# A change to a kernel

A Trainium2 kernel in Tile. Each change is traced through the code before it is run; then its result is given, and at the end why.

## The inputs

From the reference program:

~~~python
D_MODEL = 1024
BATCH = 1
SEQ = 1024
DEPTH = 1
GRID_W = 64
CTX_LEN = 256
D_MIX = D_MODEL
D_SSM = D_MIX // 2
SSM_HEADDIM = 64
SSM_HEADS = D_SSM // SSM_HEADDIM
SSM_STATE = 128
SSM_GROUPS = 2
SSM_CONV = 5
SSD_CHUNK = 128
XBC_DIM = D_SSM + 2 * SSM_GROUPS * SSM_STATE
D_CONV = D_MIX - D_SSM
CONV_WIDTH = 31
IN_COLS = D_SSM + XBC_DIM + 2 * SSM_HEADS + 2 * D_CONV
PEER_HEADS = 8
PEER_KEY_DIM = 256
N_KEYS = 128
N_EXPERTS = N_KEYS * N_KEYS
PEER_TOPK = 16
PEER_BLOCK = 128
EPS = 1e-6
kernel_name = "hymba_ssd_conformer_peer_dit_layer"
_first_inputs = setup_inputs
~~~

The reference program's inputs, by name, type and shape:

~~~text
x: float32 [1, 1024, 1024]
c: float32 [1, 1024]
ctx: float32 [1, 256, 1024]
c_ctx: float32 [1024]
ada_w: float32 [1, 1024, 6144]
ada_b: float32 [1, 6144]
norm1_w: float32 [1, 1024]
norm2_w: float32 [1, 1024]
w_in: float32 [1, 1024, 2576]
ssm_conv_w: float32 [1, 5, 1024]
ssm_conv_b: float32 [1, 1024]
ssm_dt_bias: float32 [1, 2, 8]
ssm_a_log: float32 [1, 2, 8]
ssm_d: float32 [1, 8]
ssm_norm_w: float32 [1, 512]
cfm_conv_w: float32 [1, 31, 512]
cfm_conv_b: float32 [1, 512]
cfm_ln_w: float32 [1, 512]
cfm_ln_b: float32 [1, 512]
w_out: float32 [1, 1024, 1024]
peer_wq: float32 [1, 1024, 2048]
peer_subkeys: float32 [1, 8, 2, 128, 128]
peer_u: float32 [1, 16384, 1024]
peer_v: float32 [1, 16384, 1024]
final_norm_w: float32 [1024]
~~~

## The kernel

This version passes the check below. Parts that the changes do not touch are left out, as marked.

~~~python
import math
from contextlib import ExitStack
import concourse.bass as bass
import concourse.tile as tile
from concourse import mybir
from concourse._compat import with_exitstack
F32 = mybir.dt.float32
F32R = mybir.dt.float32r
BF16 = mybir.dt.bfloat16
I32 = mybir.dt.int32
U32 = mybir.dt.uint32
AF = mybir.ActivationFunctionType
OP = mybir.AluOpType
PSUM = bass.MemoryType.PSUM
DRAM = bass.MemoryType.DRAM
P = 128
D = 1024
KD = D // P
T = 1024
NT = T // P
TC = 256
NTC = TC // P
TA = T + TC
NZ = NT + NTC
GW = 64
ROWS = T // GW
NH = 8
# ... lines 28 to 30 left out
NEXP = 16384
TOPK = 16
EPS = 1e-6
NEG = -3.0e38
# ... lines 35 to 44 stand in the diff
def mm3(nc, out, a, b, n, start=True, stop=True):
    for t, (i, j) in enumerate(((1, 0), (0, 1), (0, 0))):
        for k in range(n):
            nc.tensor.matmul(out, a(k)[i], b(k)[j], start=start and t == 0 and k == 0,
                             stop=stop and t == 2 and k == n - 1)
@with_exitstack
def layer_kernel(ctx, tc, A, dbg=None):
# ... lines 52 to 54 left out
    glob = ctx.enter_context(tc.tile_pool(name="glob", bufs=1))
    small = ctx.enter_context(tc.tile_pool(name="small", bufs=2))
    dram = ctx.enter_context(tc.tile_pool(name="dram", bufs=1, space=DRAM))
    cst = glob.tile([P, 5, P], F32, name="cst")
    nc.sync.dma_start(cst, A["consts"])
# ... lines 60 to 65 stand in the diff
        v = small.tile(shape, F32, name=name + "v")
        s = small.tile(shape, F32, name=name + "s")
        nc.vector.tensor_scalar(v, src, scale, EPS, op0=OP.mult, op1=OP.add)
        nc.scalar.activation(s, v, AF.Sqrt)
        nc.vector.reciprocal(s, s)
        q = small.tile(shape, F32, name=name + "q")
        nc.vector.tensor_tensor(q, s, s, op=OP.mult)
        nc.vector.tensor_tensor(q, q, v, op=OP.mult)
        nc.vector.tensor_scalar(q, q, -0.5, 1.5, op0=OP.mult, op1=OP.add)
        nc.vector.tensor_tensor(dst, q, s, op=OP.mult)
    s2c = glob.tile([P, KD], F32, name="s2c")
    b2c = glob.tile([P, KD], F32, name="b2c")
    n2c = glob.tile([P, KD], F32, name="n2c")
    adab = glob.tile([P, 48], F32, name="adab")
    sc = glob.tile([P, KD, 2], F32, name="sc")
# ... lines 81 to 88 stand in the diff
    cfm = mixp.tile([P, 4, T], F32, name="cfm")
    zs = mixp.tile([P, 4, T], F32, name="zs")
    xsT = mixp.tile([P, 4, TA + 4], F32, name="xsT")
    bc_st = ExitStack()
# ... lines 93 to 96 left out
    gater = mixp.tile([P, D], F32, name="gater")
# ... lines 98 to 102 left out
    lpr = bc_st.enter_context(tc.tile_pool(name="lpr", bufs=2))
    psL = bc_st.enter_context(tc.tile_pool(name="psL", bufs=1, space=PSUM))
    ada = A["ada_w"].rearrange("(k p) n -> p k n", p=P)
    inp = ExitStack()
    psA = inp.enter_context(tc.tile_pool(name="psA", bufs=3, space=PSUM))
# ... lines 108 to 113 left out
    def load(n):
        if n < len(order):
            WT[n] = wp.tile([P, KD, P], F32, name="w", bufs=1)
            nc.sync.dma_start(WT[n], A["w_in_t"][order[n]])
    def split(n):
        if n < len(order):
            w = WT[n]
            WT[n] = wp.tile([P, KD, P], F32R, name="wh"), wp.tile([P, KD, P], F32R, name="wl")
            hi_lo(nc, *WT[n], w, nc.gpsimd)
    def modulate(j):
        sl = slice(T, TA) if j else slice(0, T)
        for k in range(KD):
            src = xc[:, k] if j else xk[k]
# ... lines 127 to 131 left out
    with ExitStack() as st:
# ... lines 133 to 143 left out
        rawp = st.enter_context(tc.tile_pool(name="rawp", bufs=1, side="right"))
        raw = []
        for j in range(8):
            raw.append(rawp.tile([P, KD, 256], F32, name=f"raw{j}"))
# ... lines 148 to 160 left out
        def rows(pm, js):
# ... lines 162 to 164 left out
        def columns(j2, pm):
            rw = lpr.tile([P, KD, P], F32, name="ld")[:2].rearrange("p k n -> p (k n)")
            pT = psB.tile([P, KD, 2], F32, name="pm")
            for j in range(2):
                sl = slice(j * 512, j * 512 + 512)
# ... lines 170 to 174 left out
        pm = psA.tile([2, D], F32, name="pa")
# ... lines 176 to 187 left out
        pm = psA.tile([2, D], F32, name="pa")
        rows(pm, (4, 5))
        prb = psA.tile([P, T], F32, name="pa")
# ... lines 191 to 225 left out
    def modulation():
        nc.sync.dma_start(gater, A["ada_b"][2048:3072].partition_broadcast(P))
        last = []
        def spread(j, wa):
            row, k = j // KD, j % KD
# ... lines 231 to 235 left out
            else:
                nc.vector.scalar_tensor_tensor(wa, pr, 1.0, ident, op0=OP.mult, op1=OP.mult,
                                               accum_out=(b2c if row == 1 else s2c)[:, k:k + 1])
# ... lines 239 to 284 left out
    with ExitStack() as st:
# ... lines 286 to 301 left out
        def project(n, ctx_too):
            wh, wl = WT.pop(n)
            out = psA.tile([P, T], F32, name="pa")
            for half in range(2):
                sl = slice(half * 512, half * 512 + 512)
# ... lines 307 to 310 left out
            sl = slice(T, TA)
            mm3(nc, out_c, lambda k: (wh[:, k], wl[:, k]), lambda k: (h1h[:, k, sl], h1l[:, k, sl]), KD)
            return out, out_c
        def conv31(i, uf):
            u, acc = uf.rearrange("p (r c) -> p r c", c=GW), cfm[:, i].rearrange("p (r c) -> p r c", c=GW)
            half = K31 // 2
            n = GW if i < 2 else ROWS
            for o in range(-half, half + 1):
                if o == 0 or abs(o) >= n:
                    continue
                dst, src = slice(max(0, -o), n - max(0, o)), slice(max(0, o), n + min(0, o))
# ... lines 322 to 332 left out
        def layer_norm():
            yield -1
            pmn = psA.tile([P, T], F32, name="pa")
            for i in range(4):
                for half in range(2):
                    sl = slice(half * 512, half * 512 + 512)
                    nc.tensor.matmul(pmn[:, sl], ones, cfm[:, i, sl], start=i == 0, stop=i == 3)
            yield -1
            pvr = psA.tile([P, T], F32, name="pa")
            for i in range(4):
# ... lines 343 to 346 left out
                for half in range(2):
                    sl = slice(half * 512, half * 512 + 512)
# ... lines 349 to 402 left out
        for n, c in enumerate(order):
# ... lines 404 to 426 left out
            elif c == 20:
                dtT = cp.tile([P, TA], F32, name="t")[:16]
                nc.scalar.activation(dtT[:, :T], p[:16], AF.Copy)
                nc.scalar.activation(dtT[:, T:], pc[:16], AF.Copy)
# ... lines 431 to 433 left out
                queue.append(time_steps(pdt))
                next(queue[-1])
            else:
# ... lines 437 to 443 left out
                nc.scalar.activation(xp[:, 2:T + 2], p, AF.Copy)
                if i < 6:
                    nc.scalar.activation(xp[:, T + 6:T + 6 + TC], pc, AF.Copy)
                nc.scalar.activation(dst, xp[:, 2:2 + m], AF.Copy, scale=cw5[:, i, 2:3])
                queue.insert(min(1, len(queue)), conv5(i, xp, dst, m))
        for q in queue:
            for _ in q:
                pass
# ... lines 452 to 457 left out
        dbg("xsT", xsT)
        dbg("bcT", BT)
        dbg("cT", CT)
# ... lines 461 to 466 stand in the diff
    h2p = sel.enter_context(tc.tile_pool(name="h2p", bufs=1, side="right"))
    h2T = h2p.tile([P, KD, T], F32, name="h2T")
    y = xsT[:, :, :T]
    keys = key_products()
    def step_keys(n):
        for _ in range(n):
            next(keys, None)
    def cols(z):
        return slice(z * P, z * P + P) if z < NT else slice(T + 4 + (z - NT) * P, T + 4 + (z - NT) * P + P)
    with ExitStack() as st:
        s1p = st.enter_context(tc.tile_pool(name="s1p", bufs=1))
        s2p = st.enter_context(tc.tile_pool(name="s2p", bufs=2))
        psS = st.enter_context(tc.tile_pool(name="psS", bufs=2, space=PSUM))
        psG = st.enter_context(tc.tile_pool(name="psG", bufs=1, space=PSUM))
        xn, bn, C, E = {}, {}, {}, {}
        def natural(z):
            ctxz = z >= NT
            xn[z] = (s2p if ctxz else s1p).tile([P, 512], F32, name="xnc" if ctxz else f"xn{z}")
            bn[z] = (s2p if ctxz else s1p).tile([P, 256], F32, name="bnc" if ctxz else f"bn{z}")
            px = psG.tile([P, 4, P], F32, name="pdg")
            for i in range(4):
                nc.tensor.transpose(px[:, i], xsT[:, i, cols(z)], ident)
            nc.scalar.activation(xn[z], px.rearrange("p a b -> p (a b)"), AF.Copy)
            pb = psG.tile([P, 2, P], F32, name="pcb")
            for g in range(2):
                nc.tensor.transpose(pb[:, g], BT[:, g, cols(z)], ident)
            nc.scalar.activation(bn[z], pb.rearrange("p a b -> p (a b)"), AF.Copy)
            if not ctxz:
                nc.gpsimd.tensor_tensor(y[:, :, cols(z)], y[:, :, cols(z)], dcol[:, :, None].to_broadcast([P, 4, P]), op=OP.mult)
        def weigh(z, d):
            xw = s2p.tile([P, NH, HD], F32, name="xw")
# ... lines 498 to 500 left out
        def state(z, d, h, xw):
# ... lines 502 to 508 left out
            else:
                tmp = s2p.tile([P, 512], F32, name="htmp", bufs=1)
# ... lines 511 to 523 left out
        def carried(z, d, h):
            sl = slice(z * P, z * P + P)
# ... lines 526 to 581 left out
        def mask(z):
            em = C[z]
            sl = slice(z * P, z * P + P)
# ... lines 585 to 589 left out
        def within(z):
            em = C.pop(z)
            sl = slice(z * P, z * P + P)
# ... lines 593 to 627 left out
        for _ in keys:
# ... lines 629 to 631 left out
    with ExitStack() as st:
# ... lines 633 to 666 left out
        def first(z):
# ... lines 668 to 675 left out
            hi_lo(nc, cath[:, :4], catl[:, :4], g)
        def multiply(z, half, x1):
            xr, cath, catl = B[z]
            cs = slice(half * 512, half * 512 + 512)
            p = psO.tile([P, 512], F32, name="po")
            for k0 in (4, 0):
                mm3(nc, p, lambda k: (cath[:, k0 + k], catl[:, k0 + k]), lambda k: (woh[:, k0 + k, cs], wol[:, k0 + k, cs]), 4,
                    start=k0 == 4, stop=k0 == 0)
            return p
        def residual(z, half, x1, p):
            cs = slice(half * 512, half * 512 + 512)
            nc.vector.tensor_tensor(x1[:, cs], p, gater[:, cs], op=OP.mult)
            nc.vector.tensor_tensor(x1[:, cs], x1[:, cs], B[z][0][:, cs], op=OP.add)
        def norm2(z, x1):
            xr = B[z][0]
            nc.sync.dma_start(x1_dram[z * P:(z + 1) * P], x1)
            ss = op2.tile([P, 1], F32, name="ss")
            nc.scalar.activation(xr, x1, AF.Square, accum_out=ss)
            rsqrt(r2[:, z:z + 1], ss, 1.0 / D, [P, 1], "r2")
            nc.scalar.activation(xr, x1, AF.Copy, scale=r2[:, z:z + 1])
        def modulate2(z):
            xr = B.pop(z)[0]
            sl = slice(z * P, z * P + P)
            for k4 in range(2):
# ... lines 700 to 703 left out
                for a in range(4):
                    k = k4 * 4 + a
                    if k4:
# ... lines 707 to 714 stand in the diff
        scale(0)
        gated(1)
        for k in (4, 5, 6, 7, 0, 1, 2, 3):
            hi_lo(nc, woh[:, k], wol[:, k], h2T[:, k], nc.gpsimd if k % 2 else None)
# ... lines 719 to 721 left out
        for z in range(NT):
            x1 = op2.tile([P, D], F32, name="x1")
            if z + 1 < NT:
# ... lines 725 to 727 left out
            if z + 1 < NT:
                second(z + 1)
            if z + 2 < NT:
                gated(z + 2)
            p = multiply(z, 1, x1)
            if z + 2 < NT:
                squares(z + 2)
            if z + 1 < NT:
                first(z + 1)
            if z:
                modulate2(z - 1)
            residual(z, 1, x1, p)
            norm2(z, x1)
# ... lines 741 to 757 stand in the diff
        SC, fill = {}, []
# ... lines 759 to 769 stand in the diff
            ps = psQ.tile([P, 512], F32, name="pq")
            for k in range(KD):
                nc.tensor.matmul(ps, h2T[:, k, z * P:(z + 1) * P], m[:, k, hh * 512:hh * 512 + 512],
                                 start=k == 0, stop=k == KD - 1)
                if k % 2 and k < KD - 1:
                    yield
# ... lines 776 to 857 stand in the diff
            yield
            pt = psT.tile([P, 3, P], F32, name="pt")
# ... lines 860 to 866 stand in the diff
                    nc.tensor.matmul(pg[:, j], o2[:, j], o1[:, j], start=True, stop=True)
                return t4, pg
            def store(t4, pg):
                if t4 % 16 == 0:
                    stg[0] = gst.tile([P, P, P // 2], F32, name="stg")
                o = t4 % 16 * 4
# ... lines 873 to 889 stand in the diff
                    for j in range(4):
                        t = t4 * 4 + j
                        nc.scalar.activation(o1[:, j], iot, AF.Abs, bias=tr[:, 0, t:t + 1], scale=-1.0)
                    nc.scalar.activation(o1, o1, AF.Relu, bias=ones[:, 0:1], scale=-1.0)
                return t4, o1, o2
            stg = [None]
            got = [None] * 3
            for t4 in range(P // 4 + 3):
                if got[2]:
                    store(*got[2])
                got = [second(t4) if t4 < P // 4 else None, got[0] and first(*got[0]), got[1] and outer(*got[1])]
                yield
        def natural():
            for z, k4 in [(z, k4) for z in range(ND, NT) for k4 in range(2)]:
                pt = psT.tile([P, 4, P], F32, name="pt")
                for a in range(4):
                    nc.tensor.transpose(pt[:, a], h2T[:, k4 * 4 + a, z * P:(z + 1) * P], ident)
                hn = tp2.tile([P, 4, P], F32, name="o1")
                nc.scalar.activation(hn, pt, AF.Copy)
                nc.sync.dma_start(h2n_dram[(z - ND) * P:(z - ND + 1) * P, k4 * 512:k4 * 512 + 512],
                                  hn.rearrange("p k t -> p (k t)"))
                yield
# ... lines 912 to 970 stand in the diff
                    g = gp.tile([P, D], F32, name="gr")
# ... lines 972 to 992 stand in the diff
                    if e == 0:
# ... lines 994 to 1007 stand in the diff
        class In:
# ... lines 1009 to 1030 stand in the diff
                    nc.scalar.activation(ga[:, half * TH:half * TH + TH], self.pa[half], AF.Gelu)
                nc.vector.tensor_tensor(ga, ga, self.gm.rearrange("p b t -> p (b t)"), op=OP.mult)
                W[self.e] = wpl.tile([P, TD], F32R, name="wh"), wpl.tile([P, TD], F32R, name="wl")
                hi_lo(nc, *W[self.e], ga)
        class Out:
            def __init__(self, g, half, i):
                self.g, self.half, self.i, self.e = g, half, i, g * GE + i
                self.cs = slice(half * 512, half * 512 + 512)
            def load(self):
# ... lines 1040 to 1047 stand in the diff
                if i == 0:
                    Out.pv = [psV.tile([P, 512], F32, name=f"pv{t}") for t in range(ND)]
                wh, wl = W[self.e]
                for t in range(ND):
                    sl = slice(t * P, t * P + P)
# ... lines 1053 to 1083 stand in the diff
            if n + 1 < len(seq):
                seq[n + 1].split()
            x.mm()
            x.post()
        for _ in steps:
# ... lines 1089 to 1095 stand in the diff
    c = np.ascontiguousarray
    def col(a, n):
        return c(a.reshape(n, P).T)
    w_in = i["w_in"][0]
    order = np.concatenate([np.arange(0, 1536), np.arange(1552, 2576)])
    wt = np.zeros((21, P, KD, P), np.float32)
    wt[:20] = w_in[:, order].reshape(KD, P, 20, P).transpose(2, 1, 0, 3)
    wt[20, :, :, :16] = w_in[:, 1536:1552].reshape(KD, P, 16).transpose(1, 0, 2)
    tri = np.arange(P)
    consts = np.stack([np.eye(P), tri[:, None] <= tri[None], tri[:, None] >= tri[None], tri[:, None] < tri[None],
# ... lines 1106 to 1112 stand in the diff
        "norm1_w_c": col(i["norm1_w"][0], KD), "norm2_w_c": col(i["norm2_w"][0], KD), "norm2_w": i["norm2_w"][0],
        "w_in_t": wt,
        "ssm_conv_w_c": c(i["ssm_conv_w"][0].reshape(K5, 8, P).transpose(2, 1, 0)),
        "ssm_conv_b_c": col(i["ssm_conv_b"][0], 8),
        "dt_bias": c(i["ssm_dt_bias"][0].reshape(16)), "a_log": c(i["ssm_a_log"][0].reshape(16)),
        "ssm_d_c": c(np.repeat(i["ssm_d"][0], HD).reshape(4, P).T),
        "ssm_norm_w_c": col(i["ssm_norm_w"][0], 4),
        "cfm_conv_w_c": c(i["cfm_conv_w"][0].reshape(K31, 4, P).transpose(2, 1, 0)),
        "cfm_vec_c": c(np.stack([i["cfm_conv_b"][0], i["cfm_ln_w"][0], i["cfm_ln_b"][0]]).reshape(3, 4, P).transpose(2, 0, 1)),
# ... lines 1122 to 1124 left out
        "peer_u": i["peer_u"][0], "peer_ut": c(i["peer_u"][0].reshape(P, P, KD, P).transpose(0, 3, 2, 1)),
        "peer_v": i["peer_v"][0],
        "final_norm_w": i["final_norm_w"],
    }
def kernel(**inputs):
    import numpy as _np
    import concourse.bacc as _bacc
    from concourse.bass_utils import run_bass_kernel_spmd as _run
# ... lines 1133 to 1138 left out
    aps["out"] = nc.dram_tensor("out_0_dram", (T, D), F32, kind="ExternalOutput").ap()
# ... lines 1140 to 1142 left out
    return r.results[0]["out_0_dram"].reshape(1, T, D)
~~~

## The check

Each version is built for the chip and then run in the instruction-level simulator with its race detector on. The run must end, and the outputs must be finite and agree with the reference within bounds. A version can fail by a data race, a semaphore race, a deadlock, NaN or inf, wrong values, a read of memory that it has not written, or a refusal by the build. The simulator fills memory that was never written with NaN and refuses most reads of bytes that still belong to an earlier tile. Tile gives a tile its slot at its first write; tiles of one tag take their slots in the order in which the code first writes them, while other ready work may be reordered; a deadlock over slots is found when the kernel is built.

## Change 1, to the kernel above

~~~diff
--- before.py
+++ after.py
@@ -35,10 +35,16 @@
 ND = 5
 TD = ND * P
 TH = TD // 2
+NS = 7
 NGB = 5
+IN_US, OUT_US = 18, 11
 GE = 8
-STAIR = [(i, TOPK // (i + 1)) for i in range(TOPK)]
-NCAND = sum(n for _, n in STAIR)
+SUMS = [(0, 1, 0, 16), (1, 2, 0, 8), (2, 3, 0, 5), (3, 4, 0, 4), (4, 5, 0, 3), (5, 8, 0, 2), (8, 16, 0, 1)]
+UPPER = [(0, 1, 0, 8), (1, 2, 0, 4), (2, 4, 0, 2), (4, 8, 0, 1)]
+LOWER = [(0, 1, 8, 16), (1, 2, 4, 8), (2, 3, 2, 5), (3, 4, 2, 4), (4, 5, 1, 3), (5, 8, 1, 2), (8, 16, 0, 1)]
+NCAND, NUP = 50, 20
+def pairs(pieces):
+    return [(i, j) for i0, i1, j0, j1 in pieces for i in range(i0, i1) for j in range(j0, j1)]
 def hi_lo(nc, hi, lo, src, eng=None):
     nc.scalar.activation(hi, src, AF.Copy)
     (eng or nc.vector).tensor_tensor(lo, src, hi.bitcast(F32), op=OP.subtract)
@@ -60,6 +66,8 @@
     ident, upper, lower, lt_s, gt_s = (cst[:, i] for i in range(5))
     ones = glob.tile([P, P], F32, name="ones")
     nc.vector.memset(ones, 1.0)
+    iot = glob.tile([P, P], F32, name="iot")
+    nc.sync.dma_start(iot, A["iota"][:P].partition_broadcast(P))
     epsc = glob.tile([P, 1], F32, name="epsc")
     nc.vector.memset(epsc, EPS)
     def rsqrt(dst, src, scale, shape, name):
@@ -81,8 +89,8 @@
     m_dram = dram.tile([D, 2048], F32, name="m_dram")
     row_dram = dram.tile([1, D], F32, name="row_dram")
     x1_dram = dram.tile([T, D], F32, name="x1_dram")
-    h2_dram = dram.tile([P, KD, TD], F32, name="h2_dram")
     h2n_dram = dram.tile([T - TD, D], F32, name="h2n_dram")
+    sc_dram = dram.tile([NT - NS, 4, P, 512], F32, name="sc_dram")
     g_dram = dram.tile([ND, P, P, P], F32, name="g_dram")
     mix = ExitStack()
     mixp = mix.enter_context(tc.tile_pool(name="mixp", bufs=1))
@@ -461,6 +469,8 @@
     inp.close()
     tops = ctx.enter_context(tc.tile_pool(name="tops", bufs=1, side="right"))
     r2 = tops.tile([P, NT], F32, name="r2")
+    lex = tops.tile([P, NCAND], F32, name="lex")
+    nc.sync.dma_start(lex, A["iota"][P:].partition_broadcast(P))
     gates = tops.tile([P, NT - ND, P], F32, name="gates")
     idx = tops.tile([P, NT - ND, P], I32, name="idx")
     sel = ExitStack()
@@ -707,8 +717,6 @@
                         nc.vector.tensor_scalar(h2T[:, k, sl], pt[:, a], s2c[:, k:k + 1], b2c[:, k:k + 1], op0=OP.mult, op1=OP.add)
                     else:
                         nc.scalar.activation(h2T[:, k, sl], pt[:, a], AF.Identity, bias=b2c[:, k:k + 1], scale=s2c[:, k:k + 1])
-            if z < ND:
-                nc.sync.dma_start(h2_dram[:, :, sl], h2T[:, :, sl])
         gated(0)
         squares(0)
         second(0)
@@ -741,17 +749,124 @@
         modulate2(NT - 1)
     mix.close()
     dbg("h2T", h2T)
+    late = ExitStack()
+    e1 = e2 = hh2 = hl2 = None
+    U = {}
+    def load_u(e):
+        u = e2.tile([P, KD, P], F32, name="u")
+        nc.sync.dma_start(u, A["peer_ut"][e])
+        return u
+    def split_u(u):
+        uh = e2.tile([P, KD, P], F32R, name="uh")
+        ul = e2.tile([P, KD, P], F32R, name="ul")
+        hi_lo(nc, uh, ul, u, nc.gpsimd)
+        return uh, ul
+    def multiply_u(uh, ul, pa):
+        for t, (x, y) in enumerate(((uh, hl2), (ul, hh2), (uh, hh2))):
+            for half in range(2):
+                for k in range(KD):
+                    nc.tensor.matmul(pa[half], x[:, k], y[:, k, half * TH:half * TH + TH],
+                                     start=t == 0 and k == 0, stop=t == 2 and k == KD - 1)
+        return pa
+    def prepare():
+        U[0], U[1] = load_u(0), load_u(1)
+        for k in range(KD):
+            hi_lo(nc, hh2[:, k], hl2[:, k], h2T[:, k, :TD], nc.gpsimd)
+            if k in (2, 5):
+                U[k // 3] = split_u(U[k // 3])
+                U[2 + k // 3] = load_u(2 + k // 3)
+            yield
+        done[0] = multiply_u(*U.pop(0), [psA.tile([P, TH], F32, name="pa") for _ in range(2)])
+    done = {}
+    def select(z, tp, nh, scores, put):
+        def together(chains):
+            for c in zip(*chains):
+                for f in c:
+                    f()
+                yield len(c)
+        def top16(v8, i8, src, tmp):
+            return [lambda: nc.vector.max(v8[:, 0:8], src),
+                    lambda: nc.vector.max_index(i8[:, 0:8], v8[:, 0:8], src),
+                    lambda: nc.vector.match_replace(tmp, v8[:, 0:8], src, NEG),
+                    lambda: nc.vector.max(v8[:, 8:16], tmp),
+                    lambda: nc.vector.max_index(i8[:, 8:16], v8[:, 8:16], tmp)]
+        def stair(eng, src, c, pieces):
+            o = 0
+            for i0, i1, j0, j1 in pieces:
+                w, n = i1 - i0, j1 - j0
+                eng.tensor_tensor(c[:, :, o:o + w * n].rearrange("p h (a b) -> p h a b", b=n),
+                                  src[:, :, 0, i0:i1, None].to_broadcast([P, nh, w, n]),
+                                  src[:, :, 1, None, j0:j1].to_broadcast([P, nh, w, n]), op=OP.add)
+                o += w * n
+        for h0 in range(0, NH, nh):
+            v = tp.tile([P, nh, 2, TOPK], F32, name="v", bufs=1)
+            ix = tp.tile([P, nh, 2, TOPK], U32, name="ix", bufs=1)
+            for hh in range(nh // 2):
+                s = scores(z, h0 // 2 + hh)
+                for q in (0, 1):
+                    for n in together([top16(v[:, 2 * hh + q, p], ix[:, 2 * hh + q, p], s[:, 2 * q + p],
+                                             tp.tile([P, P], F32, name="scr", bufs=2)) for p in range(2)]):
+                        yield 0.2 * n
+            ixf = tp.tile([P, nh, 2, TOPK], F32, name="ixf", bufs=1)
+            nc.vector.tensor_copy(ixf, ix)
+            nc.vector.tensor_scalar(ixf[:, :, 0], ixf[:, :, 0], float(P), None, op0=OP.mult)
+            yield 0.3
+            cand = tp.tile([P, 2, nh, NCAND], F32, name="cand", bufs=1)
+            stair(nc.gpsimd, ixf, cand[:, 1], UPPER + LOWER)
+            stair(nc.vector, v, cand[:, 0], SUMS)
+            yield 1.0
+            best = tp.tile([P, nh, TOPK], F32, name="best", bufs=1)
+            pos = tp.tile([P, nh, TOPK], U32, name="pos", bufs=1)
+            posf = tp.tile([P, nh, TOPK], F32, name="posf", bufs=1)
+            ef, gt = put(z, h0)
+            pend = []
+            def place(n):
+                while len(pend) > n:
+                    q, oh = pend.pop(0)
+                    for i, o in enumerate(oh):
+                        nc.vector.tensor_reduce(ef[:, q, i * 8:i * 8 + 8], o, axis=mybir.AxisListType.X, op=OP.add)
+            for q2 in range(0, nh, 2):
+                for n in together([top16(best[:, q], pos[:, q], cand[:, 0, q], tp.tile([P, NCAND], F32, name="c2", bufs=2))
+                                   for q in (q2, q2 + 1)]):
+                    yield 0.12 * n
+                nc.vector.tensor_copy(posf[:, q2:q2 + 2], pos[:, q2:q2 + 2])
+                for q in (q2, q2 + 1):
+                    oh = tp.tile([P, 8, NUP + NCAND], F32, name="oh").rearrange("p a b -> p (a b)")
+                    oh = [o.rearrange("p (a b) -> p a b", a=8) for o in (oh[:, :8 * NUP], oh[:, 8 * NUP:])]
+                    for i, o in enumerate(oh):
+                        sh = [P, 8, NCAND if i else NUP]
+                        nc.vector.tensor_tensor(o, posf[:, q, i * 8:i * 8 + 8, None].to_broadcast(sh),
+                                                lex[:, None, :sh[2]].to_broadcast(sh), op=OP.is_equal)
+                        nc.gpsimd.tensor_tensor(o, o, cand[:, 1, q, None, :sh[2]].to_broadcast(sh), op=OP.mult)
+                    pend.append((q, oh))
+                    yield 0.7
+                    place(nh // 8)
+                    yield 0.7
+            eb = tp.tile([P, nh, TOPK], F32, name="eb", bufs=1)
+            nc.vector.tensor_tensor(eb, best, best[:, :, 0:1].to_broadcast([P, nh, TOPK]), op=OP.subtract)
+            nc.scalar.activation(eb, eb, AF.Exp)
+            yield 0.2
+            place(0)
+            yield 0.9
+            sm = tp.tile([P, nh], F32, name="sm")
+            nc.vector.tensor_reduce(sm, eb, axis=mybir.AxisListType.X, op=OP.add)
+            nc.vector.reciprocal(sm, sm)
+            nc.vector.tensor_tensor(gt, eb, sm[:, :, None].to_broadcast([P, nh, TOPK]), op=OP.mult)
+            if z >= ND:
+                nc.vector.tensor_copy(idx[:, z - ND, h0 * TOPK:(h0 + nh) * TOPK], ef.rearrange("p h k -> p (h k)"))
+            yield 0.8
+    def heads(t, h0, nh):
+        return t[:, h0 * TOPK:(h0 + nh) * TOPK].rearrange("p (h k) -> p h k", k=TOPK)
     with ExitStack() as st:
-        tp1 = st.enter_context(tc.tile_pool(name="tp1", bufs=1))
         tp2 = st.enter_context(tc.tile_pool(name="tp2", bufs=2))
         spl = st.enter_context(tc.tile_pool(name="spl", bufs=4))
         gst = st.enter_context(tc.tile_pool(name="gst", bufs=2))
-        psQ = st.enter_context(tc.tile_pool(name="psQ", bufs=3, space=PSUM))
         psT = st.enter_context(tc.tile_pool(name="psT", bufs=2, space=PSUM))
         psG = st.enter_context(tc.tile_pool(name="psG2", bufs=3, space=PSUM))
-        iot = tp1.tile([P, P], F32, name="iot")
-        nc.sync.dma_start(iot, A["iota"].partition_broadcast(P))
-        m = tp1.tile([P, KD, 2048], F32, name="m")
+        scr_st = ExitStack()
+        mp = scr_st.enter_context(tc.tile_pool(name="mp", bufs=1, side="right"))
+        psQ = scr_st.enter_context(tc.tile_pool(name="psQ", bufs=3, space=PSUM, side="right"))
+        m = mp.tile([P, KD, 2048], F32, name="m")
         for hh in range(4):
             cs = slice(hh * 512, hh * 512 + 512)
             nc.sync.dma_start(m[:, :, cs], m_dram.rearrange("(k p) n -> p k n", p=P)[:, :, cs])
@@ -759,11 +874,11 @@
         clock = [0.0, 0, 0]
         def tick(us):
             clock[0] += us
-            while clock[1] * 2.2 < clock[0]:
+            while clock[1] < clock[0]:
                 next(ahead, None)
-                clock[1] += 1
-            while clock[2] < clock[0] and (fill or clock[0] < 37):
-                clock[2] += 1.35
+                clock[1] += 1.7
+            while clock[2] < clock[0]:
+                clock[2] += 1.0
                 if fill and next(fill[0], fill) is fill:
                     fill.pop(0)
         def score(z, hh):
@@ -776,82 +891,44 @@
             yield
             SC[z, hh] = spl.tile([P, 4, P], F32, name="s")
             nc.scalar.activation(SC[z, hh].rearrange("p a b -> p (a b)"), ps, AF.Copy)
+            if z >= NS:
+                nc.sync.dma_start(sc_dram[z - NS, hh], SC.pop((z, hh)).rearrange("p a b -> p (a b)"))
         def scores():
-            for z in range(NT):
+            nonlocal e1, e2, psA, hh2, hl2
+            extra = [(z, hh) for z in range(NS, NT) for hh in range(4)]
+            for z in range(NS):
                 for hh in range(4):
+                    while len(SC) > 2:
+                        yield
                     yield from score(z, hh)
+                    if z and hh % 2 and extra:
+                        yield from score(*extra.pop(0))
+            for x in extra:
+                yield from score(*x)
+            for _ in range(2):
+                yield
+            scr_st.close()
+            e1 = late.enter_context(tc.tile_pool(name="e1", bufs=1, side="right"))
+            e2 = late.enter_context(tc.tile_pool(name="e2", bufs=2, side="right"))
+            psA = late.enter_context(tc.tile_pool(name="psE", bufs=3, space=PSUM, side="right"))
+            hh2 = e1.tile([P, KD, TD], F32R, name="hh2")
+            hl2 = e1.tile([P, KD, TD], F32R, name="hl2")
+            yield from prepare()
         ahead = scores()
-        def together(chains, us):
-            for c in zip(*chains):
-                for f in c:
-                    f()
-                tick(us)
-        def top16(v8, i8, src, tmp):
-            return [lambda: nc.vector.max(v8[:, 0:8], src),
-                    lambda: nc.vector.max_index(i8[:, 0:8], v8[:, 0:8], src),
-                    lambda: nc.vector.match_replace(tmp, v8[:, 0:8], src, NEG),
-                    lambda: nc.vector.max(v8[:, 8:16], tmp),
-                    lambda: nc.vector.max_index(i8[:, 8:16], v8[:, 8:16], tmp)]
-        def select(z):
-            v = tp2.tile([P, NH, 2, TOPK], F32, name="v", bufs=1)
-            ix = tp2.tile([P, NH, 2, TOPK], U32, name="ix", bufs=1)
-            for hh in range(4):
-                while (z, hh) not in SC:
-                    next(ahead, None)
-                s = SC.pop((z, hh))
-                for q in (0, 2):
-                    together([top16(v[:, 2 * hh + q // 2, p], ix[:, 2 * hh + q // 2, p], s[:, q + p],
-                                    tp2.tile([P, P], F32, name="scr")) for p in range(2)], 0.4)
-            ixf = tp2.tile([P, NH, 2, TOPK], F32, name="ixf", bufs=1)
-            nc.vector.tensor_copy(ixf, ix)
-            nc.vector.tensor_scalar(ixf[:, :, 0], ixf[:, :, 0], float(P), None, op0=OP.mult)
-            cand = tp2.tile([P, 2, NH, NCAND], F32, name="cand", bufs=1)
-            best = tp2.tile([P, NH, TOPK], F32, name="best", bufs=1)
-            pos = tp2.tile([P, NH, TOPK], U32, name="pos", bufs=1)
-            posf = tp2.tile([P, NH, TOPK], F32, name="posf", bufs=1)
-            ef = tp2.tile([P, NH, TOPK], F32, name="ef", bufs=3)
-            oh = {}
-            def stair(src, c):
-                o = 0
-                for i0, i1, n in [(i, i + 1, n) for i, n in STAIR if n > 2] + [(5, 8, 2), (8, 16, 1)]:
-                    w = i1 - i0
-                    nc.vector.tensor_tensor(c[:, :, o:o + w * n].rearrange("p h (a b) -> p h a b", b=n),
-                                            src[:, :, 0, i0:i1, None].to_broadcast([P, NH, w, n]),
-                                            src[:, :, 1, None, 0:n].to_broadcast([P, NH, w, n]), op=OP.add)
-                    o += w * n
-            def number(q):
-                nc.vector.tensor_reduce(ef[:, q], oh.pop(q), axis=mybir.AxisListType.X, op=OP.add)
-            stair(v, cand[:, 0])
-            stair(ixf, cand[:, 1])
-            for q2 in range(0, NH, 2):
-                together([top16(best[:, q], pos[:, q], cand[:, 0, q], tp2.tile([P, NCAND], F32, name="c2"))
-                          for q in (q2, q2 + 1)], 0.24)
-                nc.vector.tensor_copy(posf[:, q2:q2 + 2], pos[:, q2:q2 + 2])
-                for q in (q2, q2 + 1):
-                    oh[q] = tp2.tile([P, TOPK, NCAND], F32, name="oh")
-                    nc.vector.tensor_tensor(oh[q], posf[:, q, :, None].to_broadcast([P, TOPK, NCAND]),
-                                            iot[:, None, :NCAND].to_broadcast([P, TOPK, NCAND]), op=OP.is_equal)
-                    nc.gpsimd.tensor_tensor(oh[q], oh[q], cand[:, 1, q, None].to_broadcast([P, TOPK, NCAND]), op=OP.mult)
-                    tick(0.9)
-                    if q:
-                        number(q - 1)
-                        tick(0.9)
-            eb = tp2.tile([P, NH, TOPK], F32, name="eb", bufs=1)
-            nc.vector.tensor_tensor(eb, best, best[:, :, 0:1].to_broadcast([P, NH, TOPK]), op=OP.subtract)
-            nc.scalar.activation(eb, eb, AF.Exp)
-            sm = tp2.tile([P, NH], F32, name="sm")
-            nc.vector.tensor_reduce(sm, eb, axis=mybir.AxisListType.X, op=OP.add)
-            nc.vector.reciprocal(sm, sm)
-            gt = gates[:, z - ND] if z >= ND else tp2.tile([P, P], F32, name="gt", bufs=3)
-            nc.vector.tensor_tensor(gt.rearrange("p (h k) -> p h k", k=TOPK), eb,
-                                    sm[:, :, None].to_broadcast([P, NH, TOPK]), op=OP.mult)
-            number(NH - 1)
-            return ef.rearrange("p h k -> p (h k)"), gt
+        def scored(z, hh):
+            while (z, hh) not in SC:
+                next(ahead)
+            return SC.pop((z, hh))
+        EG = {}
+        def put(z, h0):
+            EG[z] = (tp2.tile([P, NH, TOPK], F32, name="ef", bufs=3),
+                     heads(gates[:, z - ND], 0, NH) if z >= ND else tp2.tile([P, NH, TOPK], F32, name="gt", bufs=3))
+            return EG[z]
         def gate_matrix(z, ef, gt):
-            ei = tp2.tile([P, P], I32, name="ei", bufs=1)
+            e2 = tp2.tile([P, 2, P], F32, name="e2", bufs=1)
+            ei = e2[:, 0].bitcast(I32)
             nc.vector.tensor_copy(ei, ef)
             nc.vector.tensor_scalar(ei, ei, P - 1, None, op0=OP.bitwise_and)
-            e2 = tp2.tile([P, 2, P], F32, name="e2", bufs=1)
             nc.vector.tensor_copy(e2[:, 1], ei)
             nc.vector.tensor_tensor(e2[:, 0], ef, e2[:, 1], op=OP.subtract)
             nc.vector.tensor_scalar(e2[:, 0], e2[:, 0], 1.0 / P, None, op0=OP.mult)
@@ -860,7 +937,9 @@
             for j, src in enumerate((e2[:, 0], e2[:, 1], gt)):
                 nc.tensor.transpose(pt[:, j], src, ident)
             tr = tp2.tile([P, 3, P], F32, name="tr", bufs=1)
+            yield
             nc.scalar.activation(tr, pt, AF.Copy)
+            yield
             def outer(t4, o1, o2):
                 pg = psG.tile([P, 4, P], F32, name="pg")
                 for j in range(4):
@@ -873,17 +952,20 @@
                 nc.scalar.activation(stg[0][:, :, o:o + 4].rearrange("p i t -> p t i"), pg, AF.Copy)
                 if t4 % 16 == 15:
                     t = t4 // 16 * 64
-                    nc.sync.dma_start(g_dram[z, :, :, t:t + 64], stg[0])
+                    n = 8 if z == ND - 1 and t else 1
+                    for i in range(n):
+                        si = slice(i * P // n, (i + 1) * P // n)
+                        nc.sync.dma_start(g_dram[z, :, si, t:t + 64], stg[0][:, si])
             def second(t4):
                 ts = slice(t4 * 4, t4 * 4 + 4)
-                o2 = tp2.tile([P, 4, P], F32, name="o2", bufs=3)
+                o2 = tp2.tile([P, 4, P], F32, name="o2", bufs=4)
                 nc.vector.tensor_tensor(o2, iot[:, None].to_broadcast([P, 4, P]),
                                         tr[:, 1, ts, None].to_broadcast([P, 4, P]), op=OP.is_equal)
                 nc.gpsimd.tensor_tensor(o2, o2, tr[:, 2, ts, None].to_broadcast([P, 4, P]), op=OP.mult)
                 return t4, o2
             def first(t4, o2):
                 o1 = tp2.tile([P, 4, P], F32, name="o1")
-                if t4 % 5 == 2:
+                if t4 % 2 == 0:
                     nc.vector.tensor_tensor(o1, iot[:, None].to_broadcast([P, 4, P]),
                                             tr[:, 0, t4 * 4:t4 * 4 + 4, None].to_broadcast([P, 4, P]), op=OP.is_equal)
                 else:
@@ -912,59 +994,66 @@
         def gate():
             w = gst.tile([P, P, P // 2], F32, name="stg").rearrange("p a b -> p (a b)").rearrange("p (k n) -> p k n", k=KD)
             nc.sync.dma_start(w, ada[:, :, 5120:6144])
-            yield
+            for _ in range(8):
+                yield
             for half in range(2):
                 ab = tp2.tile([P, 4, P], F32, name="o1").rearrange("p a b -> p (a b)")
                 nc.sync.dma_start(ab[:1], A["ada_b"][None, 5120 + half * 512:5632 + half * 512])
                 pg = psG.tile([P, 512], F32, name="pg")
                 for k in range(KD):
-                    nc.tensor.matmul(pg[:1], sc[:, k, 0:1], w[:, k, half * 512:half * 512 + 512], start=k == 0, stop=k == KD - 1)
+                    nc.tensor.matmul(pg[:1], sc[:, k, 0:1], w[:, k, half * 512:half * 512 + 512], start=k == 0, stop=False)
                     if k % 2:
                         yield
-                nc.vector.tensor_tensor(ab[:1], ab[:1], pg[:1], op=OP.add)
-                nc.sync.dma_start(row_dram[:, half * 512:half * 512 + 512], ab[:1])
-        fill.append(natural())
-        for z in range(NT):
-            ef, gt = select(z)
-            if z == 0:
-                fill.append(gate())
+                nc.tensor.matmul(pg[:1], ones[:1, 0:1], ab[:1], start=False, stop=True)
+                row = tp2.tile([P, 4, P], F32, name="o1").rearrange("p a b -> p (a b)")
+                nc.scalar.activation(row[:1], pg[:1], AF.Copy)
+                nc.sync.dma_start(row_dram[:, half * 512:half * 512 + 512], row[:1])
+        fill += [natural(), gate()]
+        for z in range(NS):
+            for us in select(z, tp2, NH, scored, put):
+                tick(us)
             if z < ND:
-                fill.append(gate_matrix(z, ef, gt))
-            else:
-                nc.vector.tensor_copy(idx[:, z - ND], ef)
+                fill.append(gate_matrix(z, *(t.rearrange("p h k -> p (h k)") for t in EG.pop(z))))
         for f in fill:
             for _ in f:
-                pass
+                next(ahead, None)
+        for _ in ahead:
+            pass
         dbg("idx", idx)
         dbg("gates", gates)
-    sel.close()
     with ExitStack() as st:
-        ep1 = st.enter_context(tc.tile_pool(name="ep1", bufs=1))
         ep2 = st.enter_context(tc.tile_pool(name="ep2", bufs=2))
         ep3 = st.enter_context(tc.tile_pool(name="ep3", bufs=3))
-        wpl = st.enter_context(tc.tile_pool(name="wpl", bufs=GE + 2))
+        tp1 = st.enter_context(tc.tile_pool(name="tp1", bufs=1))
+        wpl = st.enter_context(tc.tile_pool(name="wpl", bufs=GE + 1))
         gp = st.enter_context(tc.tile_pool(name="gp", bufs=NGB))
-        psA = st.enter_context(tc.tile_pool(name="psE", bufs=3, space=PSUM))
         psV = st.enter_context(tc.tile_pool(name="psV", bufs=1, space=PSUM))
-        hh2 = ep1.tile([P, KD, TD], F32R, name="hh2")
-        hl2 = ep1.tile([P, KD, TD], F32R, name="hl2")
-        acc = ep1.tile([P, ND, D], F32, name="acc")
+        acc = h2T[:, :ND]
+        h2, ac, fw = (h2T[:, ND + i] for i in range(3))
+        nc.sync.dma_start(fw, A["final_norm_w"].partition_broadcast(P))
+        def norm3(z, a, xt):
+            sf = ep2.tile([P, 2], F32, name="sf", bufs=ND)
+            nc.scalar.activation(xt, a, AF.Square, accum_out=sf[:, 0:1])
+            yield
+            rsqrt(sf[:, 1:2], sf[:, 0:1], 1.0 / D, [P, 1], "rf")
+            yield
+            nc.vector.scalar_tensor_tensor(a, a, sf[:, 1:2], fw, op0=OP.mult, op1=OP.mult)
+            nc.sync.dma_start(A["out"][z * P:(z + 1) * P, :], a)
         def finish(z, a):
             xt = gp.tile([P, D], F32, name="gr")
             nc.sync.dma_start(xt, x1_dram[z * P:(z + 1) * P, :])
             rw = gp.tile([P, D], F32, name="gr")
             nc.sync.dma_start(rw, row_dram[0].partition_broadcast(P))
+            for _ in range(5):
+                yield
             nc.vector.tensor_tensor(a, a, rw, op=OP.mult)
-            nc.sync.dma_start(rw, A["final_norm_w"].partition_broadcast(P))
+            yield
             nc.vector.tensor_tensor(a, a, xt, op=OP.add)
-            sf = ep2.tile([P, 2], F32, name="sf")
-            nc.scalar.activation(xt, a, AF.Square, accum_out=sf[:, 0:1])
-            rsqrt(sf[:, 1:2], sf[:, 0:1], 1.0 / D, [P, 1], "rf")
-            nc.vector.scalar_tensor_tensor(a, a, sf[:, 1:2], rw, op0=OP.mult, op1=OP.mult)
-            nc.sync.dma_start(A["out"][z * P:(z + 1) * P, :], a)
+            yield
+            yield from norm3(z, a, xt)
         def gathered():
             asks = [(t, b, e) for b in range(NT - ND) for t in ("peer_u", "peer_v") for e in range(P)]
-            rows = []
+            rows, done = [], iter(())
             def ask():
                 if asks:
                     t, b, e = asks.pop(0)
@@ -972,21 +1061,28 @@
                     nc.gpsimd.indirect_dma_start(out=g, out_offset=None, in_=A[t],
                                                  in_offset=bass.IndirectOffsetOnAxis(ap=idx[:, b, e:e + 1], axis=0))
                     rows.append(g)
+            nc.sync.dma_start(h2, h2n_dram[:P, :])
             for _ in range(NGB - 2):
                 ask()
             for b in range(NT - ND):
-                h2 = ep1.tile([P, D], F32, name="h2n")
-                nc.sync.dma_start(h2, h2n_dram[b * P:(b + 1) * P, :])
                 act = ep2.tile([P, P], F32, name="act")
+                wv = ep2.tile([P, P], F32, name="wv")
+                def gate(e, n):
+                    for q in range(4):
+                        qs = slice(q * 32, q * 32 + 32)
+                        if e == q * 32 + 36:
+                            nc.scalar.activation(wv[:, qs], act[:, qs], AF.Gelu)
+                        if e == q * 32 + 39:
+                            nc.vector.tensor_tensor(wv[:, qs], wv[:, qs], gates[:, b, qs], op=OP.mult)
                 for e in range(P):
                     ask()
                     g = rows.pop(0)
                     nc.vector.scalar_tensor_tensor(g, g, 1.0, h2, op0=OP.mult, op1=OP.mult, accum_out=act[:, e:e + 1])
+                    gate(e, b)
+                    next(done, None)
                     yield
-                wv = ep2.tile([P, P], F32, name="wv")
-                nc.scalar.activation(wv, act, AF.Gelu)
-                nc.vector.tensor_tensor(wv, wv, gates[:, b], op=OP.mult)
-                ac = ep1.tile([P, D], F32, name="ac")
+                if b + 1 < NT - ND:
+                    nc.sync.dma_start(h2, h2n_dram[(b + 1) * P:(b + 2) * P, :])
                 for e in range(P):
                     ask()
                     g = rows.pop(0)
@@ -994,14 +1090,34 @@
                         nc.vector.tensor_scalar(ac, g, wv[:, 0:1], None, op0=OP.mult)
                     else:
                         nc.vector.scalar_tensor_tensor(ac, g, wv[:, e:e + 1], ac, op0=OP.mult, op1=OP.add)
+                    gate(P + e, b)
                     yield
                 dbg(f"peer{ND + b}", ac)
-                finish(ND + b, ac)
+                done = finish(ND + b, ac)
+            yield from done
         steps = gathered()
         units = [0, 0]
-        def advance(n):
-            units[0] += n
-            while units[1] * NEXP // P * 4 < units[0] * (NT - ND) * 2 * P:
+        SE = {}
+        def bring(z, hh):
+            SE[z, hh] = tp1.tile([P, 4, P], F32, name="s", bufs=2)
+            nc.sync.dma_start(SE[z, hh].rearrange("p a b -> p (a b)"), sc_dram[z - NS, hh])
+        def scored(z, hh):
+            n = z * 4 + hh + 1
+            if n < NT * 4:
+                bring(n // 4, n % 4)
+            return SE.pop((z, hh))
+        def put(z, h0):
+            return tp1.tile([P, 2, TOPK], F32, name="ef"), heads(gates[:, z - ND], h0, 2)
+        def choosing():
+            bring(NS, 0)
+            for z in range(NS, NT):
+                yield from select(z, tp1, 2, scored, put)
+        choice = choosing()
+        def advance(n, us):
+            for _ in range(n):
+                next(choice, None)
+            units[0] += us
+            while units[1] * NEXP // P * (IN_US + 2 * OUT_US) < units[0] * (NT - ND) * 2 * P:
                 next(steps, None)
                 units[1] += 1
         W = {}
@@ -1009,22 +1125,18 @@
             def __init__(self, e):
                 self.e = e
             def load(self):
-                self.u = ep2.tile([P, KD, P], F32, name="u")
-                nc.sync.dma_start(self.u, A["peer_ut"][self.e])
+                if self.e > 3:
+                    U[self.e] = load_u(self.e)
                 self.gm = ep3.tile([P, ND, P], F32, name="gm")
                 nc.sync.dma_start(self.gm, g_dram[:, :, self.e, :].rearrange("b p t -> p b t"))
             def split(self):
-                self.uh = ep3.tile([P, KD, P], F32R, name="uh")
-                self.ul = ep2.tile([P, KD, P], F32R, name="ul")
-                hi_lo(nc, self.uh, self.ul, self.u, nc.gpsimd)
+                if self.e > 2:
+                    U[self.e] = split_u(U[self.e])
             def mm(self):
-                self.pa = [psA.tile([P, TH], F32, name="pa") for _ in range(2)]
-                for t, (x, y) in enumerate(((self.ul, hh2), (self.uh, hl2), (self.uh, hh2))):
-                    for half in range(2):
-                        for k in range(KD):
-                            nc.tensor.matmul(self.pa[half], x[:, k], y[:, k, half * TH:half * TH + TH],
-                                             start=t == 0 and k == 0, stop=t == 2 and k == KD - 1)
-                advance(2)
+                if self.e not in done:
+                    done[self.e] = multiply_u(*U.pop(self.e), [psA.tile([P, TH], F32, name="pa") for _ in range(2)])
+                self.pa = done.pop(self.e)
+                advance(2, IN_US)
             def post(self):
                 ga = ep2.tile([P, TD], F32, name="ga")
                 for half in range(2):
@@ -1040,8 +1152,8 @@
                 self.v = ep2.tile([P, 512], F32, name="v")
                 nc.sync.dma_start(self.v, A["peer_v"][self.e * P:(self.e + 1) * P, self.cs])
             def split(self):
-                self.vh = ep3.tile([P, 512], F32R, name="vh")
-                self.vl = ep3.tile([P, 512], F32R, name="vl")
+                self.vh = ep2.tile([P, 512], F32R, name="vh")
+                self.vl = ep2.tile([P, 512], F32R, name="vl")
                 hi_lo(nc, self.vh, self.vl, self.v)
             def mm(self):
                 i = self.i
@@ -1053,31 +1165,47 @@
                     nc.tensor.matmul(Out.pv[t], wl[:, sl], self.vh, start=i == 0, stop=False)
                     nc.tensor.matmul(Out.pv[t], wh[:, sl], self.vl, start=False, stop=False)
                     nc.tensor.matmul(Out.pv[t], wh[:, sl], self.vh, start=False, stop=i == GE - 1)
-                advance(1)
-            def post(self):
+                self.sum()
+                advance(1, OUT_US)
+            def sum(self):
+                last = self.g == NG - 1
                 if self.i == GE - 1:
                     for t in range(ND):
                         a = acc[:, t, self.cs]
                         if self.g == 0:
                             nc.scalar.activation(a, Out.pv[t], AF.Copy)
+                        elif last and self.half:
+                            nc.vector.tensor_tensor(X[t][:, :512], Out.pv[t], Out.rw[:, self.cs], op=OP.mult)
+                            nc.vector.tensor_tensor(a, a, X[t][:, :512], op=OP.add)
                         else:
                             nc.vector.tensor_tensor(a, a, Out.pv[t], op=OP.add)
+            def post(self):
+                last = self.g == NG - 1
+                if last and self.half and self.i < ND:
+                    t = self.i
+                    if t == 0:
+                        self.rw = Out.rw = e2.tile([P, D], F32, name="u")
+                        nc.sync.dma_start(self.rw, row_dram[0].partition_broadcast(P))
+                    X[t] = e2.tile([P, D], F32, name=("u", "uh", "uh", "ul", "ul")[t])
+                    nc.sync.dma_start(X[t], x1_dram[t * P:(t + 1) * P, :])
+                    nc.gpsimd.tensor_tensor(acc[:, t], acc[:, t], Out.rw, op=OP.mult)
+                    nc.gpsimd.tensor_tensor(acc[:, t], acc[:, t], X[t], op=OP.add)
+        X = {}
         NG = NEXP // P // GE
         seq = [In(i) for i in range(GE)]
         for g in range(NG):
             seq += [Out(g, 0, i) for i in range(GE)]
             if g + 1 < NG:
-                seq += [In((g + 1) * GE + i) for i in range(2)]
+                seq += [In((g + 1) * GE + i) for i in range(1)]
             seq += [Out(g, 1, i) for i in range(GE)]
             if g + 1 < NG:
-                seq += [In((g + 1) * GE + i) for i in range(2, GE)]
+                seq += [In((g + 1) * GE + i) for i in range(1, GE)]
+        for e in (1, 2):
+            if e == 2:
+                U[2] = split_u(U[2])
+            done[e] = multiply_u(*U.pop(e), [psV.tile([P, 512], F32, name=f"pv{2 * e - 2 + i}")[:, :TH] for i in range(2)])
         for x in seq[:2]:
             x.load()
-        for k in range(KD):
-            hf2 = ep2.tile([P, TD], F32, name="ga")
-            nc.sync.dma_start(hf2, h2_dram[:, k])
-            hi_lo(nc, hh2[:, k], hl2[:, k], hf2)
-        seq[0].split()
         for n, x in enumerate(seq):
             if n + 2 < len(seq):
                 seq[n + 2].load()
@@ -1089,7 +1217,11 @@
             pass
         for z in range(ND):
             dbg(f"peer{z}", acc[:, z])
-            finish(z, acc[:, z])
+        ends = [norm3(z, acc[:, z], X[z]) for z in range(ND)]
+        while ends:
+            ends = [f for f in ends if next(f, f) is not f]
+    late.close()
+    sel.close()
 def layout(inputs):
     import numpy as np
     i = {k: np.asarray(v) for k, v in inputs.items()}
@@ -1106,7 +1238,7 @@
                        tri[:, None] > tri[None]], 1).astype(np.float32)
     return {
         "consts": consts,
-        "iota": np.arange(P).astype(np.float32),
+        "iota": np.array([*range(P), *(pairs(SUMS).index(x) for x in pairs(UPPER + LOWER))], np.float32),
         "x": c(i["x"][0]), "xT": c(i["x"][0].T), "ctx": c(i["ctx"][0]), "ctxT": c(i["ctx"][0].T),
         "cc": c(np.stack([i["c"][0], i["c_ctx"]], 1).reshape(KD, P, 2).transpose(1, 0, 2)),
         "ada_w": i["ada_w"][0], "ada_b": i["ada_b"][0], "ada_b_c": col(i["ada_b"][0], 48),
~~~

### Trace

1. The hunks, in order.
 - Constants: `NS = 7`, candidate lists `SUMS`, `UPPER`, `LOWER`.
 - `iot` moves to `glob`; `lex` joins `tops`; `h2_dram` goes, `sc_dram` [1,4,128,512] comes.
 - `late`, `e1`, `e2`, `U`, `done`, `prepare`, and a generator `select` over `nh` heads.
 - First stage: `mp` and `psQ` on the right side, closed inside `scores()` and followed by `e1`, `e2`, `psE`.
 - `gate_matrix`: `ei` becomes a view of `e2`, yields are added, `o2` has 4 slots, the last store is split.
 - `gate()` adds its bias by a matmul.
 - Expert stage: `acc`, `h2`, `ac`, `fw` live in `h2T`; `finish` and `norm3` are generators; `choosing()` selects z=7; `wpl` has 9 slots; tail sums use `X` and `Out.rw`.
 - `iota` grows by 50 entries.

2. Candidate tables. `SUMS` gives 16+8+5+4+3+6+8 = 50. `UPPER` gives 8+4+4+4 = 20, `LOWER` 8+4+3+2+2+3+8 = 30. Row 4: `UPPER` has j=0, `LOWER` j=1,2, `SUMS` j=0..2; row 7: 0 and 1 against 0..1. The sets agree. Can a rank 0..7 candidate lie outside `UPPER`? Pair (i,j) has (i+1)(j+1)-1 pairs at least as large, so it needs (i+1)(j+1) ≤ 8, which is exactly `UPPER`. `lex` holds the `SUMS` position of each permuted pair, and `cand[:, 1]` is built in the permuted order, so the one-hot meets its own number. `iota` has 178 entries: `[:P]` fills `iot`, `[P:]` fills the 50 of `lex`.

3. `oh` is 8·70 = 560 floats, cut at 160 into 8×20 and 8×50. With nh=8, two slots: q=0 stays pending, q=1 is added, `place(1)` reduces q=0, then q=2 takes its slot. With nh=2, `place(0)` empties each before the next, which suits one slot. `ef[:, q, i*8:i*8+8]` covers both halves. Each one-hot is written on DVE, multiplied on Pool and reduced on DVE through tracked tiles.

4. `ef` and `gt` have three slots. A select spends about 16 + 1.3 + 4.8 + 11.2 + 1.9 = 35 us, hence 35 fill steps. `natural` and `gate` use about 24, inside z=0. `gate_matrix(0)` starts near 35, (1) near 75, (2) near 115, (3) near 155. The `ef` of z=3 is written near 123, z=5 near 193, z=6 near 230; their predecessors z=0, 2, 3 were read in the first steps of those generators. No use is emitted too late.

5. `scores()` and `spl`. Can `while len(SC) > 2: yield` spin for ever under `scored`? Keys are produced and popped in order, so a missing key implies an empty `SC`. Three waiting, one popped and an extra z=7 tile would make five against four slots; but `score` yields four times before it asks for the extra tile, and by then the popped tile's vector reads are all written, so the extra copy merely waits for reads that stand before it in the code. Each extra goes to `sc_dram` and leaves `SC`. The four extras are drawn from z=1 on, and `for x in extra` is a backstop.

6. SBUF. After `scr_st.close()`, m's 65536 bytes are free. `hh2` and `hl2` take 2·20480 = 40960; `u`, `uh`, `ul` take 3·2·4096 = 24576; together exactly 65536. First-stage left side: `tp2` goes from about 32592 to 32208 bytes (oh 6400→4480, ei −512, o2 +2048), `spl` and `gst` unchanged, `iot` only moves; on the right side `lex` adds 200. The total does not grow. Expert stage left: ep2 about 24.6K, ep3 7680, wpl 9·5120 = 46080, gp 20480, tp1 about 10K, near 104K, below the first stage's 105.9K beside the same right side. The mixing phases gain `iot`'s 512 bytes and later `lex`'s 200; their totals are partly left out.

7. PSUM. psT 2 + psG2 3 + psQ 3 = 8 banks; psE 3 replaces psQ; later psV 5 + psE 3 = 8. `pa` is 320 floats, one bank. `done[1]` uses pv0, pv1 and `done[2]` pv2, pv3; `In(1).post` and `In(2).post` read them before the first Out asks for pv again.

8. Slots of `u`/`uh`. `prepare`: u0, u1 loaded; k=2 splits 0 and loads 2; k=5 splits 1 and loads 3. `done[0]` pops 0. Then `done[1]`, split 2 into slot 0, `done[2]`. At n=2, `load_u(4)` takes the slot of u2, already split; `In(3).split` takes uh1's slot, already multiplied. At n=4, uh5 takes uh3's, multiplied at n=3. `wpl`: 8 in a group plus one prefetched is 9, matching `range(1)`.

9. Overlay on `h2T`. Readers are `score`, `natural` and `prepare`, all drained by the fill and `for _ in ahead` loops before `fw`, `h2` or `acc` is written; the same tile carries the dependency. `h2` for b+1 is loaded after the dot loop of b. `ac` is overwritten at the second loop of b+1, and `finish` needs about ten of the 128 earlier `next(done, None)` calls. `done` in `gathered` is local, as is `e2` in `gate_matrix`, so neither disturbs the outer names.

10. `gp` has 5 slots. After e=0: three rows plus xt and rw, all five. At e=1 `ask()` wants a sixth before the oldest row's use in code. Does that close a cycle? That row is already filled and its DVE use does not depend on the new gather, so it may go first and free the slot. `rw` goes after five more steps. The wait clears.

11. Gates. Columns q·32..q·32+31 are complete at e=q·32+31; Gelu comes at +36 and the product at +39. For q=3 those are 132 and 135, that is e=4 and 7 of the second loop, before e=96 uses them. z=7: `choosing` has about 100 steps at four per expert block, done near block 25; b=2 gathers begin near block 85. `bring` stops at 32 and two `s` slots suffice.

12. Tail. Posts i=0..4 of the last half form acc·rw + x1 over 1024 columns; the first half's peer sum is already complete. At i=7, X[t] receives pv·rw for the second half and is added: the same total. The X tiles use u, uh, uh, ul, ul, with `rw` in the other u slot; the last In is long past. PSUM is read only on DVE and ACT, and Pool touches SBUF only.

13. `gate()`: a K=1 matmul of `ones` and `ab` accumulates with start=False after the group's start; the Trainium skill's PSUM page says such a write adds where the bit is set, and row 0's bits are set. `ei` shares `e2[:, 0]`, but is copied into `e2[:, 1]` before being overwritten.

14. Forecast: a pass. The riskiest new access is the `h2T` overlay with pools swapped mid-stage; `for _ in ahead: pass` and the tile's own tracking close it. What remains is unseen space in the earlier phases and the five-slot `gr` wait.

Verdict before the run: it passes the check (chance of passing: 80 in 100).

### Result

The version passed the check.

## Why change 1 passed

A near version read memory that it had not written, or went out of bounds:

~~~text
RuntimeError: Attempt to read data for sbuf tensor gates_2213 (id: 167) accessed memory that's potentially conflicting with
  - h1l_342 (line 210, id: 58)
~~~

From that version to this one:

~~~diff
--- before.py
+++ after.py
@@ -923,5 +923,5 @@
         def put(z, h0):
             EG[z] = (tp2.tile([P, NH, TOPK], F32, name="ef", bufs=3),
-                     heads(gates[:, 0], 0, NH) if z >= ND else tp2.tile([P, NH, TOPK], F32, name="gt", bufs=3))
+                     heads(gates[:, z - ND], 0, NH) if z >= ND else tp2.tile([P, NH, TOPK], F32, name="gt", bufs=3))
             return EG[z]
         def gate_matrix(z, ef, gt):
~~~

The column of `gates` that each block writes is where this could most easily have broken. The tile is `[P, NT - ND, P]`, so it has three columns. Inside `select`, the `gt` returned by `put` is written by `tensor_tensor(gt, eb, ...)`.

The first-stage loop `for z in range(NS)` covers z = 5 and 6, and `heads(gates[:, z - ND], 0, NH)` sends them to columns 0 and 1. z = 7 is chosen later: the second `put` returns `heads(gates[:, z - ND], h0, 2)`, and four calls with h0 = 0, 2, 4, 6 fill the 128 entries of column 2. The inner `gate` reads `gates[:, b, qs]` for b = 0, 1, 2, so each column has a writer.

In the near version `heads(gates[:, 0], 0, NH)` put z = 5 and z = 6 both in column 0, and column 1 had no writer. The message reports a read of `gates_2213` in memory that may conflict with `h1l_342`. It names no column; the unwritten column 1, read at b = 1, is the likely one.

The rule that decides, given by the check and the message, is that the simulator refuses most reads of bytes that still belong to an earlier tile, as it did this read of `gates`. What the chip would do with those bytes: not run.

The trace in hindsight. The outcome was forecast correctly, but no step decided this risk. Step 11 follows the columns and timing of Gelu and the z = 7 selection, yet never lists which `z` writes `gates` columns 0 and 1. Step 14 names the `h2T` overlay as riskiest.

Step 6 is false in one item: "ep2 about 24.6K". The tiles come to about 19.6K; with 24.6K the listed items would give about 108.9K, while the stated "near 104K" fits 19.6K.

The pass settles the doubts of step 14: space in the earlier phases and the five-slot `gr` wait of step 10. Step 6 rested partly on left-out lines for the mixing phases.

To carry over. When a change splits the writing of one indexed tile between two stages, list for each index the stage and line that writes it, and match that list against every index the reader uses.
